# A change to a kernel

A Trainium2 kernel in Tile. Each change is traced through the code before it is run; then its result is given, and at the end why.

## The inputs

From the reference program:

~~~python
D_MODEL = 1024
BATCH = 1
SEQ = 2048
DEPTH = 1
GRID_W = 64
N_META = 16
NA_HEADS = 8
NA_HEAD_DIM = 64
NA_WIDTH = NA_HEADS * NA_HEAD_DIM
WIN_ROWS = 8
WIN_COLS = 16
DN_HEADS = 4
DN_KEY_DIM = 128
DN_VAL_DIM = 128
DN_QK_WIDTH = DN_HEADS * DN_KEY_DIM
DN_V_WIDTH = DN_HEADS * DN_VAL_DIM
CONV_W = 5
CHUNK = 64
MIX_WIDTH = NA_WIDTH + DN_V_WIDTH
D_FF = ((8 * D_MODEL + 3 * 256 - 1) // (3 * 256)) * 256
IN_SPLITS = (NA_WIDTH, NA_WIDTH, NA_WIDTH,
             DN_QK_WIDTH, DN_QK_WIDTH, DN_V_WIDTH, DN_V_WIDTH,
             2 * DN_HEADS, 2 * DN_HEADS)
IN_WIDTH = sum(IN_SPLITS)
EPS = 1e-6
NEG = -1e30
kernel_name = 'hybrid_natten_gated_deltanet_block'
_first_inputs = setup_inputs
_narrow_inputs = setup_inputs
~~~

The reference program's inputs, by name, type and shape:

~~~text
x: float32 [1, 2048, 1024]
meta_tokens: float32 [16, 1024]
g_mix: float32 [1, 1024]
w_in: float32 [1, 1024, 3600]
na_rel_bias: float32 [1, 8, 15, 31]
dn_conv_w: float32 [1, 5, 1536]
dn_a_log: float32 [1, 2, 4]
dn_dt_bias: float32 [1, 2, 4]
dn_norm_g: float32 [1, 128]
w_out: float32 [1, 1024, 1024]
g_ffn: float32 [1, 1024]
w_gate: float32 [1, 1024, 2816]
w_up: float32 [1, 1024, 2816]
w_down: float32 [1, 2816, 1024]
g_final: float32 [1024]
~~~

## The kernel

This version passes the check below. Parts that the changes do not touch are left out, as marked.

~~~python
from contextlib import ExitStack
import concourse.bass as bass
import concourse.tile as tile
from concourse import mybir
from concourse.masks import make_identity
from concourse._compat import with_exitstack
F32 = mybir.dt.float32
F32R = mybir.dt.float32r
I32 = mybir.dt.int32
AF = mybir.ActivationFunctionType
ALU = mybir.AluOpType
PSUM = bass.MemoryType.PSUM
DRAM = bass.MemoryType.DRAM
P = 128
NT = 2048
NM = 16
L = NT + NM
D = 1024
KB = 8
NTILE = 16
EPS = 1e-6
NEG = -1e30
HT = NT // 2
KEEP = 4
UCOL = (400, 384, 258)
def bc(ap, shape):
    return ap.to_broadcast(shape)
def rsqrt_small(nc, pool, out, a, tag):
    shape = list(a.shape)
    ii = pool.tile(shape, I32, name=tag + "_i")
    t = pool.tile(shape, F32, name=tag + "_t")
# ... lines 32 to 43 left out
    def __init__(self):
        self.q = []
        self.done = 0
    def add(self, gen, ready=lambda: True):
        self.q.append((gen, ready))
    def step(self, n=1):
        while n > 0 and self.q and self.q[0][1]():
            try:
                next(self.q[0][0])
                n -= 1
            except StopIteration:
                self.q.pop(0)
                self.done += 1
    def drain(self):
        while self.q:
            self.step(1)
def invert_lanes(nc, U, Y, T, n):
    nc.gpsimd.memset(Y, 0.0)
    nc.gpsimd.memset(Y.rearrange("p r i -> p (r i)")[:, 0:n * n:n + 1], 1.0)
    lanes = Y.shape[0]
    for j in range(n - 1):
        r, c = j + 1, n - 1 - j
        t = T[:, 0:r * c].rearrange("p (r c) -> p r c", c=c)
        nc.vector.tensor_tensor(t, bc(Y[:, 0:r, j:j + 1], [lanes, r, c]), bc(U[:, j:j + 1, j + 1:n], [lanes, r, c]), ALU.mult)
        nc.vector.tensor_tensor(Y[:, 0:r, j + 1:n], Y[:, 0:r, j + 1:n], t, ALU.subtract)
        if j % 4 == 3:
            yield
# ... lines 71 to 83 left out
def phase_a(tc, S, x, meta, g_mix_b, w_feat, w_nat0, w_nat, conv_w, a_log, dt_bias):
    nc = tc.nc
    with ExitStack() as es:
        upool = es.enter_context(tc.tile_pool(name="uT", bufs=1))
        wpool = es.enter_context(tc.tile_pool(name="wA", bufs=2))
        xp = es.enter_context(tc.tile_pool(name="xA", bufs=3))
        cv = es.enter_context(tc.tile_pool(name="cvA", bufs=2))
        sm = es.enter_context(tc.tile_pool(name="smA", bufs=2))
        pacc = es.enter_context(tc.tile_pool(name="pacc", bufs=3, space=PSUM))
        ptp = es.enter_context(tc.tile_pool(name="ptp", bufs=2, space=PSUM))
        Q = Ctx()
        Q.u = es.enter_context(tc.tile_pool(name="preU", bufs=1))
        Q.g = es.enter_context(tc.tile_pool(name="preG", bufs=1))
        Q.pp = es.enter_context(tc.tile_pool(name="prePS", bufs=3, space=PSUM))
        Q.xp = xp
        cw = sm.tile([P, 12, 5], F32, name="cw", bufs=1)
        gb = xp.tile([P, D], F32, name="gb", bufs=1)
        km = sm.tile([P, 4, NM], F32, name="km", bufs=1)
        U = Ctx()
        post, pre = Side(), Side()
        def split(hi, lo, src):
            raw = wpool.tile(list(src.shape), F32, name="raw")
            nc.sync.dma_start(raw, src)
            nc.scalar.copy(hi, raw)
            nc.gpsimd.tensor_tensor(lo, raw, hi, ALU.subtract)
        def load_feat(b):
            hl = wpool.tile([P, 2, KB, P], F32R, name="wf", bufs=3)
            for q in range(2):
                ks = slice(q * 4, q * 4 + 4)
                split(hl[:, 0, ks], hl[:, 1, ks], w_feat[b][:, ks])
            return hl
        def load_nat(src, n):
            hl = wpool.tile([P, 2, KB, 272], F32R, name="wn", bufs=1)
            for q in range(4):
                ks = slice(q * 2, q * 2 + 2)
                split(hl[:, 0, ks, 0:n], hl[:, 1, ks, 0:n], src[:, ks])
            return hl
        rsx = sm.tile([P, 20], F32, name="rsx", bufs=1)
        nc.gpsimd.memset(rsx, 1.0)
        def rcol(job, half):
            r0, np_, off, is_meta = job
            return 16 if is_meta else (r0 // P if np_ == P else (8 if half == 0 else 7))
        def load_x(job):
            r0, np_, off, is_meta = job
            if np_ == 2:
                xt = cv.tile([P, 9, P], F32, name="nat", bufs=1).rearrange("p a b -> p (a b)")[:, 0:D]
            else:
                xt = xp.tile([P, D], F32, name="xt")
            nc.sync.dma_start(xt[0:np_], meta if is_meta else x[r0:r0 + np_, :])
            return xt
        def square(job, xt, half):
            np_ = job[1]
            junk = xp.tile([P, D], mybir.dt.bfloat16, name="junk", bufs=1)
            c = rcol(job, half)
            nc.scalar.activation(junk[0:np_], xt[0:np_], AF.Square, accum_out=rsx[0:np_, c:c + 1])
        def finish_rs(c0, c1, np_):
            v = rsx[0:np_, c0:c1]
            ss = sm.tile([P, 20], F32, name="ssx")[0:np_, 0:c1 - c0]
            nc.vector.tensor_scalar(ss, v, 1.0 / D, EPS, op0=ALU.mult, op1=ALU.add)
            rsqrt_small(nc, sm, v, ss, f"rx{np_}_{c1 - c0}")
        def prep_rs():
            for ncol, jobs in half_plan(0, False):
                for job in jobs:
                    square(job, load_x(job), 0)
                    yield
            finish_rs(0, 8, P)
            finish_rs(16, 17, NM)
            yield
        def put(job, xt, ci, half, early=False):
# ... lines 153 to 160 left out
            for hf in range(2):
                pt = ptp.tile([P, 4, P], F32, name="tp")
# ... lines 163 to 168 left out
        def build(half, halo, known):
            U.plan = half_plan(half, halo)
            U.h, U.l = [], []
            for ci, (ncol, jobs) in enumerate(U.plan):
                U.h.append(upool.tile([P, KB, UCOL[ci]], F32R, name=f"uh{ci}"))
                U.l.append(upool.tile([P, KB, UCOL[ci]], F32R, name=f"ul{ci}"))
                if known:
                    with tc.high_priority(600):
                        for job in jobs:
                            put(job, load_x(job), ci, half)
                    continue
                xs = [(job, load_x(job)) for job in sorted(jobs, key=lambda j: -j[1])]
                if ci == 0:
                    nc.sync.dma_start(gb, bc(g_mix_b, [P, D]))
                    load(0)
                    nc.sync.dma_start(cw, conv_w)
                for job, xt in xs:
                    square(job, xt, half)
                cs = [rcol(job, half) for job in jobs]
                finish_rs(min(cs), max(cs) + 1, P)
                for n, (job, xt) in enumerate(xs):
                    put(job, xt, ci, half, n != 1)
        def tick(n_pre):
            post.step(2)
            pre.step(n_pre)
        units, W = [], {}
        def load(u):
            if u < len(units) and u not in W:
                kind, arg = units[u][0], units[u][1]
                W[u] = load_feat(arg) if kind == "f" else load_nat(*arg)
        def ahead(u):
            load(u)
            load(u + 1)
            if u + 2 < len(units) and units[u + 2][0] == "f":
                load(u + 2)
        def dense_feat(u, ci, c0, c1):
            hl = W[u]
            ps = pacc.tile([P, 512], F32, name="acc")
            i = 0
            for k in range(KB):
                for a, l in ((0, 0), (0, 1), (1, 0)):
                    nc.tensor.matmul(ps[:, 0:c1 - c0], hl[:, a, k, :], (U.h, U.l)[l][ci][:, k, c0:c1],
                                     start=(i == 0), stop=(i == 23))
                    i += 1
            return ps
        def run_feat(u, ci):
            kind, b, cols, evac, fin, n_pre = units[u]
            c0, c1 = cols[ci]
            evac(ci, dense_feat(u, ci, c0, c1))
            tick(n_pre)
            if ci == 2:
                fin()
                W.pop(u)
        def run_nat(u, ci):
            kind, (src, n), with_meta, evac, fin, n_pre = units[u]
            hl = W[u]
            for r0, np_, off, is_meta in U.plan[ci][1]:
                if np_ == 2 or (is_meta and not with_meta):
                    continue
                ps = pacc.tile([P, 512], F32, name="acc")
                i = 0
                for k in range(KB):
                    for a, l in ((0, 0), (1, 0), (0, 1)):
                        nc.tensor.matmul(ps[0:np_, 0:n], (U.h, U.l)[l][ci][:, k, off:off + np_], hl[:, a, k, 0:n],
                                         start=(i == 0), stop=(i == 23))
                        i += 1
                evac(r0 // P, np_, is_meta, ps)
                tick(n_pre)
            if ci == 2:
                W.pop(u)
        def run(u, ci):
            (run_feat if units[u][0] == "f" else run_nat)(u, ci)
        def evac_v(h0, off):
            def f(t, np_, is_meta, ps):
                if off:
                    nc.scalar.copy(S.ba_m[:, 0] if is_meta else S.ba[:, t, :], ps[0:np_, 0:16])
                vs = sm.tile([P, 256], F32, name="vs")
                nc.scalar.copy(vs[0:np_], ps[0:np_, off:off + 256])
                if is_meta:
                    vm = S.vm[h0:h0 + 4]
                    nc.sync.dma_start(vm.rearrange("h p d -> p h d"), vs[0:NM].rearrange("p (h d) -> p h d", h=4))
                    for hf in range(2):
                        for h in range(4):
                            nc.sync.dma_start(S.vx[hf, h0 + h, :, 40:42, :].rearrange("(o r) c d -> o r (c d)", o=4),
                                              bc(vm[h].rearrange("(o r c) d -> o r (c d)", o=1, c=2), [4, 8, P]))
                    return
                for r in range(2):
                    for hf in range(2):
                        s = r * 64 + hf * 24
                        nc.sync.dma_start(S.vx[hf, h0:h0 + 4, 2 * t + r, 0:40, :].rearrange("h c d -> c h d"),
                                          vs[s:s + 40].rearrange("p (h d) -> p h d", h=4))
            return f
        def evac_z(zi):
            def f(t, np_, is_meta, ps):
                zs = sm.tile([P, 256], F32, name="vs")
                nc.scalar.activation(zs, ps[:, 0:256], AF.Silu)
                nc.sync.dma_start(S.zx[t * P:(t + 1) * P, zi * 256:(zi + 1) * 256], zs)
            return f
        def dn_block(b, half, n_pre):
            kind, h = "kqv"[b // 4], b % 4
            T = HT + (NM if half == 0 else 0)
            st = Ctx()
            st.raw = None
            def evac(ci, ps):
                if st.raw is None:
                    st.raw = cv.tile([P, HT + NM + 4], F32, name="cr", bufs=3)
                    z = 0 if half == 0 else T + 2
                    nc.gpsimd.memset(st.raw[:, z:z + 2], 0.0)
                    st.pos = 2 if half == 0 else 0
                n = U.plan[ci][0]
                nc.scalar.copy(st.raw[:, st.pos:st.pos + n], ps[:, 0:n])
                st.pos += n
            def fin():
                raw = st.raw
                t = cv.tile([P, HT + NM], F32, name="ct")
                tt = t[:, 0:T]
                nc.scalar.activation(tt, raw[:, 0:T], AF.Copy, scale=cw[:, b, 0:1])
                for j in range(1, 5):
                    nc.vector.scalar_tensor_tensor(tt, raw[:, j:j + T], cw[:, b, j:j + 1], tt, op0=ALU.mult, op1=ALU.add)
                nc.scalar.activation(tt, tt, AF.Silu)
                post.add(post_conv(tc, S, cv, sm, ptp, kind, h, half, t))
            cols = [(0, n) for n, _ in half_plan(half, True)]
            return ("f", b, cols, evac, fin, n_pre)
        def na_k(hp, half, n_pre):
            st = Ctx()
            st.raw = None
            cols = [(0, 400 if half == 0 else 384), (0, 384), (0, 256)]
            def evac(ci, ps):
                if st.raw is None:
                    st.raw, st.pos = cv.tile([P, HT + NM + 4], F32, name="cr", bufs=3), 0
                n = cols[ci][1]
                nc.scalar.copy(st.raw[:, st.pos:st.pos + n], ps[:, 0:n])
                st.pos += n
            def fin():
                raw = st.raw
                o = 0
                if half == 0:
                    o = NM
                    nc.scalar.copy(km[:, hp], raw[:, 0:NM])
                grid = raw[:, o:o + HT].rearrange("p (r c) -> p r c", c=64)
                mv = bc(km[:, hp].rearrange("p (o r c) -> p o r c", o=1, c=2), [P, 2, 8, 2])
                for hf in range(2):
                    khl = cv.tile([P, 2, 16, 42], F32R, name="ct")
                    g = grid[:, :, hf * 24:hf * 24 + 40]
                    hm = khl[:, 0, :, 40:42].rearrange("p (o r) c -> p o r c", o=2)
                    lm = khl[:, 1, :, 40:42].rearrange("p (o r) c -> p o r c", o=2)
                    nc.scalar.copy(khl[:, 0, :, 0:40], g)
                    nc.scalar.copy(hm, mv)
                    nc.vector.tensor_tensor(khl[:, 1, :, 0:40], g, khl[:, 0, :, 0:40], ALU.subtract)
                    nc.vector.tensor_tensor(lm, mv, hm, ALU.subtract)
                    for a in range(2):
                        nc.sync.dma_start(S.kx[2 * hp + a, hf, :, half * 672:(half + 1) * 672].rearrange("(l d) n -> d l n", l=2),
                                          khl[a * 64:(a + 1) * 64].rearrange("p l r c -> p l (r c)").bitcast(F32))
            return ("f", 12 + hp, cols, evac, fin, n_pre)
        def na_q(hp, half, n_pre):
            st = Ctx()
            st.raw = None
            o = NM if half == 0 else 0
            cols = [(o, o + 384), (0, 384), (0, 256)]
            def evac(ci, ps):
                if st.raw is None:
                    st.raw = cv.tile([P, HT + NM + 4], F32, name="cr", bufs=3)
                qv = st.raw[:, 0:HT].rearrange("p (h r c) -> p h r c", h=2, c=32)
                r0, n = (0, 6, 12)[ci], (384, 384, 256)[ci]
                nc.scalar.activation(qv[:, :, r0:r0 + n // 64, :], ps[:, 0:n].rearrange("p (r h c) -> p h r c", h=2, c=32),
                                     AF.Copy, scale=0.125)
            def fin():
                for a in range(2):
                    nc.sync.dma_start(S.qx[2 * hp + a, :, :, half * 512:(half + 1) * 512].rearrange("f d n -> d f n"),
                                      st.raw[a * 64:(a + 1) * 64, 0:HT].rearrange("p (f n) -> p f n", f=2))
            return ("f", 16 + hp, cols, evac, fin, n_pre)
        n_pre = 2
        passes = []
        for half in (1, 0):
            us = [dn_block(b, half, n_pre) for b in (0, 4, 1, 5, 2, 6, 3, 7, 8, 9, 10, 11)]
            us.insert(1, ("n", (w_nat0, 272), True, evac_v(0, 16), None, n_pre))
            us.insert(3, ("n", (w_nat[0], 256), True, evac_v(4, 0), None, n_pre))
            passes.append(us)
        for half in (0, 1):
            us = [na_k(hp, half, n_pre) for hp in range(4)] + [na_q(hp, half, n_pre) for hp in range(4)]
            us.insert(1, ("n", (w_nat[1], 256), False, evac_z(0), None, n_pre))
            us.insert(3, ("n", (w_nat[2], 256), False, evac_z(1), None, n_pre))
            passes.append(us)
        for us in passes:
            units.extend(us)
        u0 = 0
        for pi, us in enumerate(passes):
            if pi == 0:
                build(1, True, False)
                post.add(prep_rs())
            elif pi == 1:
                build(0, True, True)
            elif pi == 3:
                build(1, False, True)
            n = len(us)
            groups = [[0, 1]] + [[i] for i in range(2, n - 2)] + [[n - 2, n - 1]]
            for gi, grp in enumerate(groups):
# ... lines 366 to 370 left out
                if gi == 0 and pi == 0:
# ... lines 372 to 374 left out
                if gi == 0 and pi == 1:
# ... lines 376 to 382 left out
def post_conv(tc, S, cv, sm, ptp, kind, h, half, t):
    nc = tc.nc
    o = NM if half == 0 else 0
    c0 = half * 8
    groups = [list(range(4)), list(range(4, 8))]
    if half == 0 and kind != "q":
        groups.append([8])
    def cols(i):
        return (0, NM) if i == 8 else (o + i * P, P)
    nat = cv.tile([P, 9, P], F32, name="nat", bufs=1) if kind != "q" else None
    if kind != "v":
        ss = sm.tile([P, 9], F32, name="kss")
        junk = sm.tile([P, P], mybir.dt.bfloat16, name="kjunk", bufs=1)
# ... lines 396 to 398 left out
    for g in groups:
        pt = ptp.tile([P, 4, P], F32, name="tp")
# ... lines 401 to 416 left out
    rs = sm.tile([P, 9], F32, name="krs")
    rsqrt_small(nc, sm, rs, ss, "kr")
    if kind == "q":
        nc.vector.tensor_scalar(S.rq[:, h, c0:c0 + 8], rs[:, 0:8], 128.0 ** -0.5, None, op0=ALU.mult)
        nc.sync.dma_start(S.dx[c0:c0 + 8, h, :, 1, :].rearrange("c p i -> p c i"), tv)
        return
    for g in groups:
        for tt in g:
            np_ = cols(tt)[1]
# ... lines 426 to 430 left out
    for g in groups:
        pt = ptp.tile([P, 4, P], F32, name="tp")
# ... lines 433 to 440 left out
def gates(tc, S, Q, half, a_log, dt_bias):
# ... lines 442 to 444 left out
    buf = Q.xp.tile([P, D], F32, name="xt")
    pos = [0]
    def carve(n):
        pos[0] += n
        return buf[:, pos[0] - n:pos[0]]
# ... lines 450 to 462 left out
    if half == 0:
        nc.gpsimd.memset(S.beta[:, :, 16:17], 0.0)
        jobs.append((NM, 8, 9, S.ba_m, S.beta[0:NM, :, 16:17]))
    for np_, a, b, src, beta in jobs:
        sl = (slice(0, np_), slice(None), slice(a, b))
        bsrc = src[:, :, 0:8].rearrange("p c d -> p d c")
        asrc = src[:, :, 8:16].rearrange("p c d -> p d c")
# ... lines 470 to 490 left out
    pg = Q.pp.tile([P, 512], F32, name="pp")
# ... lines 492 to 508 left out
    pt = Q.pp.tile([P, 512], F32, name="pp")
# ... lines 510 to 523 left out
def meta_state(tc, S, Q):
    nc = tc.nc
    buf = Q.xp.tile([P, D], F32, name="xt")
    kv = buf[0:NM].rearrange("p (h a d) -> p h a d", h=4, a=2)
    nc.sync.dma_start(kv, S.mnat.rearrange("h p a d -> p h a d"))
    ulf = Q.g.tile([P, 32, 32], F32, name="ul").rearrange("p a b -> p (a b)")
    mb = ulf[:, 256:512]
    def carve(i):
        return mb[:, i * 64:(i + 1) * 64].rearrange("p (h i) -> p h i", h=4)
    gb, kT, U, Y = carve(0), carve(1), carve(2), carve(3)
    gb, U, Y = gb[0:NM], U[0:NM], Y[0:NM]
    nc.sync.dma_start(gb, bc(S.growm.rearrange("(o h) i -> o h i", o=1), [NM, 4, NM]))
    nc.sync.dma_start(kT, S.mkT.rearrange("h p i -> p h i"))
    yield
    pk_ = Q.pp.tile([P, 512], F32, name="pp")
    pk = pk_[0:NM, 0:64].rearrange("p (h i) -> p h i", h=4)
    for h in range(4):
        nc.vector.tensor_scalar(gb[:, h], gb[:, h], S.gc[0:NM, h, 16:17], 0.0, op0=ALU.subtract, op1=ALU.min)
        nc.tensor.matmul(pk[:, h], kT[:, h], kT[:, h], start=True, stop=True)
    nc.scalar.activation(gb, gb, AF.Exp)
    yield
    for h in range(4):
        nc.vector.scalar_tensor_tensor(U[:, h], pk[:, h], S.beta[0:NM, h, 16:17], gb[:, h], op0=ALU.mult, op1=ALU.mult)
    nc.sync.dma_start(S.lm[0].rearrange("h r i -> r h i"), U)
    yield
    ul = ulf[0:4, 0:256].rearrange("p (b i) -> p b i", i=NM)
    yl = Q.g.tile([P, 32, 32], F32, name="yl")[0:4, 0:8].rearrange("p a (b i) -> p (a b) i", i=NM)
    tl = Q.g.tile([P, 256], F32, name="tl")[0:4]
    nc.sync.dma_start(ul, S.lm[0])
    yield
    yield from invert_lanes(nc, ul, yl, tl, NM)
    nc.sync.dma_start(S.lm[1], yl)
    yield
    nc.sync.dma_start(Y, S.lm[1].rearrange("h r i -> r h i"))
    yield
    pv_ = Q.pp.tile([P, 512], F32, name="pp")
    pv = pv_[0:NM].rearrange("p (h d) -> p h d", h=4)
    for h in range(4):
        nc.tensor.matmul(pv[:, h], Y[:, h], kv[:, h, 1], start=True, stop=True)
    yield
    for h in range(4):
        nc.vector.tensor_scalar(kv[:, h, 1], pv[:, h], S.bkd[0:NM, h, 16:17], None, op0=ALU.mult)
    ps = Q.pp.tile([P, 4, P], F32, name="pp")
    for h in range(4):
        nc.tensor.matmul(ps[:, h], kv[:, h, 0], kv[:, h, 1], start=True, stop=True)
    yield
    s0 = Q.g.tile([P, 32, 32], F32, name="yl").rearrange("p a b -> p (a b)")[:, 0:512]
    nc.scalar.copy(s0, ps.rearrange("p h d -> p (h d)"))
    nc.sync.dma_start(S.S0d, s0)
def pre_unit(tc, S, Q, hp, half):
# ... lines 574 to 576 left out
    U = [Q.u.tile([P, 16, P], F32, name=f"U{d}") for d in range(2)]
    kqs = Q.g.tile([P, 32, 32], F32, name="ul").rearrange("p (n c x) y -> p n c (x y)", n=2, c=4)
    rws = Q.g.tile([P, 32, 32], F32, name="yl").rearrange("p (n c x) y -> p n c (x y)", n=4, c=2)
    for a in range(2):
        h = 2 * hp + a
        for g in range(4):
# ... lines 583 to 592 left out
            E = []
            for e, d in ((0, 0), (1, 1), (2, 1)):
                ex = Q.g.tile([P, 2, P], F32, name=f"E{e}")
# ... lines 596 to 605 left out
            pk = Q.pp.tile([P, 2, 2, P], F32, name="pp")
# ... lines 607 to 614 left out
            for d in range(2):
                qd = Q.g.tile([P, 2, P], F32, name="qd", bufs=2)
# ... lines 617 to 624 left out
    ul = Q.g.tile([P, 32, 32], F32, name="ul")
    yl = Q.g.tile([P, 32, 32], F32, name="yl")
    tl = Q.g.tile([P, 256], F32, name="tl")
# ... lines 628 to 635 left out
    af = Q.u.tile([P, 16, 64], F32, name="af")
    ab = Q.u.tile([P, 16, 64], F32, name="ab")
# ... lines 638 to 640 left out
    def back(dst, v, d, q):
        nc.sync.dma_start(dst, lane[v, d, q].rearrange("c r i -> r c i"))
    back(af[0:32, :, 0:32], 2, 0, 0)
    back(af[64:96, :, 0:32], 2, 0, 2)
    for q in range(4):
        b = slice(q * 32, q * 32 + 32)
        back(mb[b, :, b], 2, 1, q)
    for q in range(4):
        b = slice(q * 32, q * 32 + 32)
        back(mf[b, :, b], 1, 0, q)
    back(af[32:64, :, 32:64], 2, 0, 1)
# ... lines 652 to 657 left out
    for d in range(2):
        M, A = U[d], (af, ab)[d]
        z = Q.pp.tile([P, 16, 32], F32, name="pp")
# ... lines 661 to 665 left out
        zs = Q.u.tile([P, 16, 32], F32, name="zs", bufs=2)
# ... lines 667 to 672 left out
        p = Q.pp.tile([P, 16, 32], F32, name="pp")
# ... lines 674 to 693 left out
        for hf in range(2):
            cs = slice(hf * 8, hf * 8 + 8)
            z = Q.pp.tile([P, 8, 64], F32, name="pp")
            for c in range(8):
                cc = hf * 8 + c
                nc.tensor.matmul(z[64:128, c], M[0:64, cc, 64:128], (A if d == 0 else M)[0:64, cc, 0:64], start=True, stop=True)
            zs = Q.u.tile([P, 8, 64], F32, name="zs", bufs=2)
# ... lines 701 to 704 left out
            p = Q.pp.tile([P, 8, 64], F32, name="pp")
# ... lines 706 to 718 left out
def phase_b(tc, S, W, rel, norm_g):
    nc = tc.nc
    LV = 5
    vd = [None]
    with ExitStack() as es:
        pool = lambda name, bufs, **k: es.enter_context(tc.tile_pool(name=name, bufs=bufs, reuse_waits="tile", **k))
        op = pool("b_o", 1)
        xp = pool("b_x", 2)
        sp = pool("b_s", 2)
        kp = pool("b_k", 2)
        ap_ = pool("b_a", 2)
        pa_ = pool("b_psS", 4, space=PSUM)
        pz_ = pool("b_psC", 4, space=PSUM)
        oacc = op.tile([P, 16, 4, P], F32, name="oacc")
        S.ng = op.tile([P, P], F32, name="ng")
        nc.sync.dma_start(S.ng, bc(norm_g, [P, P]))
        S.S0 = op.tile([P, 4, P], F32, name="S0")
        nc.sync.dma_start(S.S0.rearrange("p h d -> p (h d)"), S.S0d)
        heads = {}
        def att_at(i):
            blk, j = i // 16, i % 16
            if blk < 7:
                return blk * 2 + j // 8, blk % 2, j // 8, j % 8
            return 14 + (j // 4) % 2, 1, (j // 4) % 2, j % 4 + (4 if j < 8 else 0)
        def att_head(n):
            return n // 4 * 2 + n % 2, (n // 2) % 2
        def att_load(n):
            h, hf = att_head(n)
            kk = kp.tile([P, 1344], F32R, name="k")
            nc.sync.dma_start(kk.bitcast(F32), S.kx[h, hf])
            q1 = kp.tile([P, HT], F32R, name="q1")
            q2 = kp.tile([P, HT], F32R, name="q2")
            qr = kp.tile([P, HT], F32, name="qr", bufs=1)
            for d in range(2):
                nc.sync.dma_start(qr[d * 64:(d + 1) * 64], S.qx[h, hf])
            b = kp.tile([P, 2, 504], F32, name="b")
            for r in range(4):
                nc.sync.dma_start(b[r * 32:(r + 1) * 32], rel[h, hf, :, :, (3 - r) * 42:(15 - r) * 42])
            heads[n] = (kk, q1, q2, b, h, hf, qr)
        def att_split(n):
            kk, q1, q2, b, h, hf, qr = heads[n]
            nc.scalar.copy(q1, qr)
            nc.vector.tensor_tensor(q2, qr, q1, ALU.subtract)
        tiles = {}
        def att_geo(i):
            g = att_at(i)[3]
            r0 = min(max(4 * g - 4, 0), 24)
            nch, w = (3, 112) if g in (0, 7) else (4, 120)
            return g, r0 * 42, nch, w
        def att_v(i):
            g, k0, nch, w = att_geo(i)
            h, hf = att_head(att_at(i)[0])
            v = ap_.tile([120, 4, 64], F32, name="v", bufs=LV + 1)
            n = nch * w
            vd[0] = nc.sync.dma_start(v[0:w, 0:nch], S.vx[hf, h].rearrange("r c d -> (r c) d")[k0:k0 + n].rearrange("(p c) d -> p c d", c=nch))
            tiles[i] = Ctx()
            tiles[i].v = v
        def att_s(i):
            g, k0, nch, w = att_geo(i)
            n = nch * w
            t = tiles[i]
            kk, q1, q2, b, h, hf, qr = heads[att_at(i)[0]]
            ps = pa_.tile([P, 512], F32, name="y")
            gs = slice(g * P, (g + 1) * P)
            nc.tensor.matmul(ps[:, 0:n], q1[:, gs], kk[:, k0:k0 + n], start=True, stop=False)
            nc.tensor.matmul(ps[:, 0:n], q2[:, gs], kk[:, k0:k0 + n], start=False, stop=True)
            bias = b[:, 1, 168:504] if g == 0 else (b[:, 1, 0:336] if g == 7 else b[:, 0, 0:480])
            t.sb = ap_.tile([P, 480], F32, name="sb", bufs=3)
            t.mx = ap_.tile([P, 4], F32, name="mx", bufs=6)
            nc.vector.tensor_tensor_reduce(out=t.sb[:, 0:n], in0=ps[:, 0:n], in1=bias, scale=1.0, scalar=-3.0e38,
                                           op0=ALU.add, op1=ALU.max, accum_out=t.mx[:, 0:1])
            nc.gpsimd.tensor_scalar(t.mx[:, 1:2], t.mx[:, 0:1], -1.0, None, op0=ALU.mult)
            nc.scalar.activation(t.sb[:, 0:n], t.sb[:, 0:n], AF.Exp, bias=t.mx[:, 1:2], accum_out=t.mx[:, 2:3])
        def att_t(i):
            g, k0, nch, w = att_geo(i)
            t = tiles[i]
            pt = pa_.tile([P, 4, P], F32, name="y")
            for c in range(nch):
                nc.tensor.transpose(pt[0:w, c], t.sb[:, c:nch * w:nch], S.ident)
            t.pT = ap_.tile([120, 4, P], F32, name="pT")
            nc.scalar.copy(t.pT[0:w, 0:nch], pt[0:w, 0:nch])
        ys = [None, None]
        def att_o(i):
# ... lines 802 to 805 left out
            if a == 0 and g % 4 == 0:
                ys[up] = ap_.tile([P, 4, 2, 64], F32, name=f"ys{up}", bufs=1)
            po = pa_.tile([P, 64], F32, name="y")
# ... lines 809 to 811 left out
            nc.vector.tensor_scalar(ys[up][:, g % 4, a], po, t.mx[:, 3:4], None, op0=ALU.mult)
            if a == 1 and g % 4 == 3:
                y4 = S.y.rearrange("(g r f c) d -> f r c g d", r=4, f=2, c=32)
                for r in range(4):
                    nc.sync.dma_start(y4[hf, r, :, g - 3:g + 1, pair * P:(pair + 1) * P],
                                      ys[up][r * 32:(r + 1) * 32].rearrange("p g a d -> p g (a d)"))
        st = {}
# ... lines 819 to 822 left out
        def scan_load(s):
            for d in range(2):
                c = s if d == 0 else 15 - s
                if c not in dxt:
                    dxt[c] = W.tile([P, 4, 4, P], F32, name="w")
                    nc.sync.dma_start(dxt[c], S.dx[c].rearrange("h p a i -> p h a i"))
                xqt[d, c] = xp.tile([P, 4, 2, P], F32, name=f"xq{d}")
                nc.sync.dma_start(xqt[d, c], S.xq[d, c].rearrange("h p a i -> p h a i"))
        def geo(i):
            s, j = i // 8, i % 8
            h, d = j // 2, j % 2
            return s, h, d, (s if d == 0 else 15 - s)
        def scan_a(i):
            s, h, d, c = geo(i)
            ld = dxt[c][:, h]
            col = slice(c, c + 1)
            dh = d * 4 + h
            oc = oacc[:, c, h]
            S_ = st[h, d]
# ... lines 842 to 844 left out
            pa = pz_.tile([P, 2, P], F32, name="z")
            nc.tensor.matmul(pa[:, 0], ld[:, 0], S_, start=True, stop=True)
            nc.tensor.matmul(pa[:, 1], ld[:, 1], S_, start=True, stop=True)
            R = sp.tile([P, P], F32, name="R", bufs=3)
# ... lines 849 to 854 left out
        def scan_b(i):
            s, h, d, c = geo(i)
            col = slice(c, c + 1)
            dh = d * 4 + h
            pb = pz_.tile([P, P], F32, name="z")
            nc.tensor.matmul(pb, xqt[d, c][:, h, 0], sc[i], start=True, stop=True)
            vn = sp.tile([P, 2, P], F32, name="vn", bufs=3)
# ... lines 862 to 869 left out
        def scan_c(i):
            s, h, d, c = geo(i)
            col = slice(c, c + 1)
            dh = d * 4 + h
            vn = sc.pop(i)
            oc = oacc[:, c, h]
            pc = pz_.tile([P, 2, P], F32, name="z")
            if s < 15:
                nc.tensor.matmul(pc[:, 1], dxt[c][:, h, 2], vn[:, 1], start=True, stop=True)
                ns = sp.tile([P, P], F32, name=f"S{dh}")
# ... lines 880 to 890 left out
        def norm_load(s):
            N = Ctx()
            N.z = []
            for c in (s, 15 - s):
                z = sp.tile([P, 4, P], F32, name="z", bufs=2)
                nc.sync.dma_start(z, S.zx[c * P:(c + 1) * P, :].rearrange("p (h d) -> p h d", h=4))
                nc.gpsimd.tensor_tensor(z, z, bc(S.ng.rearrange("p (o d) -> p o d", o=1), [P, 4, P]), ALU.mult)
                N.z.append(z)
            return N
        def norm(s):
            N = norm_load(s)
            yield
            ss = sp.tile([P, 2, 4], F32, name="oss")
            f = sp.tile([P, 2, 4], F32, name="of")
            junk = sp.tile([P, P], F32, name="ojunk", bufs=1)
# ... lines 906 to 922 left out
        N = 128
        nq = Side()
        att_load(0)
        scan_load(0)
        att_split(0)
        for i in range(LV):
            att_v(i)
        att_s(0)
        for i in range(N + 3):
            if i % 8 == 0 and i + 8 < N:
                with tc.issue_after(vd[0].ins):
                    scan_load(i // 8 + 1)
            if (i % 8 == 1 and i < 112) or i == 112:
                with tc.issue_after(vd[0].ins):
                    att_load(15 if i == 112 else (i + 7) // 8)
            if (i % 8 == 5 and i < 112) or i == 114:
                att_split(15 if i == 114 else (i + 3) // 8)
            if 0 <= i - 1 < N:
                att_t(i - 1)
            if i < N:
                scan_a(i)
            if i + 1 < N:
                att_s(i + 1)
            if i + LV < N:
                att_v(i + LV)
            if 0 <= i - 1 < N:
                scan_b(i - 1)
# ... lines 950 to 962 left out
def phase_c(tc, S, st, W, x, w_out, g_ffn, w_gate, w_up, w_down, g_final, out):
    nc = tc.nc
    NFF = 22
    G = 2
    with ExitStack() as es:
        up = es.enter_context(tc.tile_pool(name="u2", bufs=2, reuse_waits="tile"))
        ap_ = es.enter_context(tc.tile_pool(name="accC", bufs=8, reuse_waits="tile"))
        sm = es.enter_context(tc.tile_pool(name="smC", bufs=4, reuse_waits="tile"))
        pg_ = es.enter_context(tc.tile_pool(name="pgC", bufs=2, space=PSUM))
        pd_ = es.enter_context(tc.tile_pool(name="pdC", bufs=2, space=PSUM))
        pt_ = es.enter_context(tc.tile_pool(name="ptC", bufs=2, space=PSUM))
        def rstd(src, junk, tag):
            ss = sm.tile([P, 1], F32, name="ss")
            rs = sm.tile([P, 1], F32, name="rs")
            nc.scalar.activation(junk, src, AF.Square, accum_out=ss)
            nc.vector.tensor_scalar(ss, ss, 1.0 / D, EPS, op0=ALU.mult, op1=ALU.add)
            rsqrt_small(nc, sm, rs, ss, tag)
            return rs
        def split_T(src, dh, dl):
            for hf in range(2):
                pt = pt_.tile([P, 4, P], F32, name="tp")
                for q in range(4):
                    k = hf * 4 + q
                    nc.tensor.transpose(pt[:, q], src[:, k * P:(k + 1) * P], S.ident)
                ks = slice(hf * 4, hf * 4 + 4)
                nc.scalar.copy(dh[:, ks], pt)
                nc.vector.tensor_tensor(dl[:, ks], pt, dh[:, ks], ALU.subtract)
        def new_u2():
            return [(up.tile([P, KB, 512], F32R, name="u2h"), up.tile([P, KB, 512], F32R, name="u2l")) for _ in range(2)]
        def put_u2(u2, j, src):
            uh, ul = u2[j // 4]
            o = slice((j % 4) * P, (j % 4 + 1) * P)
            for hf in range(2):
                pt = pt_.tile([P, 4, P], F32, name="tp")
                for q in range(4):
                    k = hf * 4 + q
                    nc.tensor.transpose(pt[:, q], src[:, k * P:(k + 1) * P], S.ident)
                for q in range(4):
                    k = hf * 4 + q
                    nc.scalar.activation(uh[:, k, o], pt[:, q], AF.Copy, scale=gf[:, k:k + 1])
                    nc.vector.scalar_tensor_tensor(ul[:, k, o], pt[:, q], gf[:, k:k + 1], uh[:, k, o], op0=ALU.mult, op1=ALU.subtract)
        def split(hl, src):
            raw = st.tile(list(src.shape), F32, name="yu")
            nc.sync.dma_start(raw, src)
            nc.scalar.copy(hl[:, 0], raw)
            nc.vector.tensor_tensor(hl[:, 1], raw, hl[:, 0], ALU.subtract)
            return hl
        gf = sm.tile([P, KB], F32, name="gf", bufs=1)
        nc.sync.dma_start(gf, g_ffn)
        u2 = new_u2()
        acc = {}
        with tc.tile_pool(name="oC", bufs=2, side="right", reuse_waits="tile") as op:
            wo = [split(W.tile([P, 2, D], F32R, name="w"), w_out[:, k]) for k in range(KB)]
            order = list(range(8, 16)) + list(range(8))
            yT, hs, us = {}, {}, {}
            def load(j):
                rows = slice(order[j] * P, (order[j] + 1) * P)
                yt = st.tile([P, D], F32, name="yu")
                nc.sync.dma_start(yt, S.y[rows, :])
                h1 = ap_.tile([P, D], F32, name="h1")
                nc.sync.dma_start(h1, x[rows, :])
                yT[j], hs[j] = yt, h1
            def trans(j):
                yh = op.tile([P, KB, P], F32R, name="yh")
                yl = op.tile([P, KB, P], F32R, name="yl")
                split_T(yT[j], yh, yl)
                yT[j] = (yh, yl)
            def project(j):
                yh, yl = yT.pop(j)
                for hf in range(2):
                    cs = slice(hf * 512, hf * 512 + 512)
                    ps = pd_.tile([P, 512], F32, name="pd")
                    i = 0
                    for k in range(KB):
                        for a, b in ((0, 0), (0, 1), (1, 0)):
                            nc.tensor.matmul(ps, (yh, yl)[a][:, k], wo[k][:, b, cs], start=(i == 0), stop=(i == 23))
                            i += 1
                    nc.vector.tensor_tensor(hs[j][:, cs], ps, hs[j][:, cs], ALU.add)
            def norm(j):
                u = op.tile([P, D], F32, name="u")
                rs = rstd(hs[j], u, "r1")
                nc.vector.tensor_scalar(u, hs[j], rs, None, op0=ALU.mult)
                us[j] = u
            def finish(j):
                t = order[j]
                rows = slice(t * P, (t + 1) * P)
                u, h1 = us.pop(j), hs.pop(j)
                if t >= 8:
                    nc.sync.dma_start(S.h1[rows, :], h1)
                    nc.sync.dma_start(S.u2[rows, :], u)
                else:
                    acc[t] = h1
                    put_u2(u2, t, u)
            load(0)
# ... lines 1057 to 1069 left out
        with tc.tile_pool(name="fC", bufs=4, reuse_waits="tile") as fp, tc.tile_pool(name="f2C", bufs=3, reuse_waits="tile") as f2:
            gl = fp.tile([P, D], F32, name="gvec", bufs=1)
            nc.sync.dma_start(gl, bc(g_final, [P, D]))
            for blk in range(2):
                if blk == 1:
                    u2 = new_u2()
                    for j in range(8):
                        rows = slice((8 + j) * P, (9 + j) * P)
                        with tc.high_priority(400):
                            u = st.tile([P, D], F32, name="yu")
                            nc.sync.dma_start(u, S.u2[rows, :])
                        with tc.high_priority(400):
                            put_u2(u2, j, u)
                        h1 = ap_.tile([P, D], F32, name="h1")
                        nc.sync.dma_start(h1, S.h1[rows, :])
                        acc[8 + j] = h1
                for gi in range(NFF // G):
                    hT, wd = [], []
                    for j in range(G):
                        f = gi * G + j
                        wg = split(W.tile([P, 2, KB, P], F32R, name="w"), w_gate[f])
                        wu = split(W.tile([P, 2, KB, P], F32R, name="w"), w_up[f])
                        wd.append(split(W.tile([P, 2, D], F32R, name="w"), w_down[f]))
                        ht = f2.tile([P, 2, 1024], F32R, name="hT")
                        hT.append(ht)
                        for ch in range(2):
                            pgu = []
                            for w, nm in ((wg, "pg"), (wu, "pu")):
                                ps = pg_.tile([P, 512], F32, name=nm)
                                i = 0
                                for k in range(KB):
                                    for a, b in ((0, 0), (0, 1), (1, 0)):
                                        nc.tensor.matmul(ps, w[:, a, k], u2[ch][b][:, k], start=(i == 0), stop=(i == 23))
                                        i += 1
                                pgu.append(ps)
                            sg = fp.tile([P, 512], F32, name="sg", bufs=2)
                            nc.scalar.activation(sg, pgu[0], AF.Silu)
                            nc.vector.tensor_tensor(sg, pgu[1], sg, ALU.mult)
                            cs = slice(ch * 512, ch * 512 + 512)
                            nc.scalar.copy(ht[:, 0, cs], sg)
                            nc.vector.tensor_tensor(ht[:, 1, cs], sg, ht[:, 0, cs], ALU.subtract)
                    for j8 in range(8):
                        a_ = acc[blk * 8 + j8]
                        ts_ = slice(j8 * P, (j8 + 1) * P)
                        for hf in range(2):
                            cs = slice(hf * 512, hf * 512 + 512)
                            ps = pd_.tile([P, 512], F32, name="pd")
                            i = 0
# ... lines 1118 to 1122 left out
                        if gi == NFF // G - 1:
                            t = blk * 8 + j8
                            rs = rstd(a_, st.tile([P, D], F32, name="yu"), "rf")
                            nc.vector.scalar_tensor_tensor(a_, a_, rs, gl, op0=ALU.mult, op1=ALU.mult)
                            nc.sync.dma_start(out[t * P:(t + 1) * P, :], a_)
def scratch(tc, es):
    S = Ctx()
    nc = tc.nc
    dp = es.enter_context(tc.tile_pool(name="dram", bufs=1, space=DRAM))
    S.kx = dp.tile([8, 2, P, 1344], F32, name="kx")
    S.qx = dp.tile([8, 2, 64, HT], F32, name="qx")
    S.vx = dp.tile([2, 8, 32, 42, 64], F32, name="vx")
    S.vm = dp.tile([8, NM, 64], F32, name="vm")
    S.zx = dp.tile([NT, 512], F32, name="zx")
    S.dx = dp.tile([16, 4, P, 4, P], F32, name="dx")
    S.xq = dp.tile([2, 16, 4, P, 2, P], F32, name="xq")
    S.mnat = dp.tile([4, NM, 2, P], F32, name="mnat")
    S.S0d = dp.tile([P, 4 * P], F32, name="S0d")
    S.mkT = dp.tile([4, P, NM], F32, name="mkT")
    S.y = dp.tile([NT, D], F32, name="y")
    S.h1 = dp.tile([NT, D], F32, name="h1d")
    S.u2 = dp.tile([NT, D], F32, name="u2d")
    S.grow = dp.tile([2, 8, 8, P], F32, name="grow")
    S.growm = dp.tile([4, NM], F32, name="growm")
    S.lm = dp.tile([2, 4, NM, NM], F32, name="lm")
    S.lane = [dp.tile([3, 2, 4, 16, 32, 32], F32, name=f"lane{h}") for h in range(4)]
    cp = es.enter_context(tc.tile_pool(name="const", bufs=1))
    S.ident = cp.tile([P, P], F32, name="ident")
    make_identity(nc, S.ident)
    return S
def scratch_ab(tc, S, es):
    cp = es.enter_context(tc.tile_pool(name="constAB", bufs=1))
    S.ba = cp.tile([P, NTILE, 16], F32, name="ba")
    S.ba_m = cp.tile([NM, 1, 16], F32, name="ba_m")
    S.rq = cp.tile([P, 4, NTILE], F32, name="rq")
    for n in ("beta", "gc", "neg_eg", "eg", "kd", "bkd", "cd"):
        setattr(S, n, cp.tile([P, 8, 17], F32, name=n))
# ... lines 1160 to 1162 left out
    for hf in range(2):
# ... lines 1164 to 1175 left out
def layout(i):
# ... lines 1177 to 1182 left out
    feat = np.concatenate([w[:, 2048:2560], w[:, 1536:2048], w[:, 2560:3072], w[:, 512:1024], w[:, 0:512]], 1)
    o["w_feat"] = feat.reshape(KB, P, 20, P).transpose(2, 1, 0, 3)
    n0 = np.concatenate([w[:, 3584:3600], w[:, 1024:1280]], 1)
    o["w_nat0"] = n0.reshape(KB, P, 272).transpose(1, 0, 2)
    n1 = np.concatenate([w[:, 1280:1536], w[:, 3072:3584]], 1)
    o["w_nat"] = n1.reshape(KB, P, 3, 256).transpose(2, 1, 0, 3)
    c = i["dn_conv_w"][0]
    c = np.concatenate([c[:, 512:1024], c[:, 0:512], c[:, 1024:1536]], 1)
    o["w_out"] = i["w_out"][0].reshape(KB, P, D).transpose(1, 0, 2)
    o["g_ffn"] = i["g_ffn"].reshape(KB, P).T
    o["g_final"] = i["g_final"].reshape(1, D)
    for n in ("w_gate", "w_up"):
        o[n] = i[n][0].reshape(KB, P, 22, P).transpose(2, 1, 0, 3)
    o["w_down"] = i["w_down"][0].reshape(22, P, D)
    o["rel"] = rel_layout(i["na_rel_bias"][0])
# ... lines 1198 to 1202 left out
_ARGS = ("x", "meta", "g_mix", "w_feat", "w_nat0", "w_nat", "conv_w", "rel", "a_log", "dt_bias", "norm_g",
         "w_out", "g_ffn", "w_gate", "w_up", "w_down", "g_final")
@with_exitstack
def block_kernel(ctx: ExitStack, tc: tile.TileContext, x, meta, g_mix, w_feat, w_nat0, w_nat, conv_w, rel, a_log,
                 dt_bias, norm_g, w_out, g_ffn, w_gate, w_up, w_down, g_final, out):
    S = scratch(tc, ctx)
    with ExitStack() as es:
        scratch_ab(tc, S, es)
        phase_a(tc, S, x, meta, g_mix, w_feat, w_nat0, w_nat, conv_w, a_log, dt_bias)
        st = ctx.enter_context(tc.tile_pool(name="stC", bufs=3, side="right"))
        W = ctx.enter_context(tc.tile_pool(name="W", bufs=2 * KEEP, side="right", reuse_waits="tile"))
        phase_b(tc, S, W, rel, norm_g)
    phase_c(tc, S, st, W, x, w_out, g_ffn, w_gate, w_up, w_down, g_final, out)
def kernel(**inputs):
    import numpy as _np
    import concourse.bacc as _bacc
    from concourse.bass_utils import run_bass_kernel_spmd as _run
    nc = _bacc.Bacc("TRN2", target_bir_lowering=False, num_devices=1)
    lay = layout({k: _np.asarray(v) for k, v in inputs.items()})
    arrays, args = {}, []
    for name in _ARGS:
        a = _np.ascontiguousarray(lay[name])
        arrays[f"in_{name}_dram"] = a
        args.append(nc.dram_tensor(f"in_{name}_dram", a.shape, mybir.dt.from_np(a.dtype), kind="ExternalInput").ap())
    args.append(nc.dram_tensor("out_0_dram", (NT, D), F32, kind="ExternalOutput").ap())
    with tile.TileContext(nc, schedule_with_timeline_sim=True) as tc:
        block_kernel(tc, *args)
    r = _run(nc, [arrays], core_ids=[0])
    return r.results[0]["out_0_dram"].reshape(1, NT, D)
~~~

## The check

Each version is built for the chip and then run in the instruction-level simulator with its race detector on. The run must end, and the outputs must be finite and agree with the reference within bounds. A version can fail by a data race, a semaphore race, a deadlock, NaN or inf, wrong values, a read of memory that it has not written, or a refusal by the build. The simulator fills memory that was never written with NaN and refuses most reads of bytes that still belong to an earlier tile. Tile gives a tile its slot at its first write; tiles of one tag take their slots in the order in which the code first writes them, while other ready work may be reordered; a deadlock over slots is found when the kernel is built. The race detector takes semaphore waits and drains, with what follows from them, as order. Queue order serves between TensorE's matmuls and transposes, except in the row-tile case below; on another engine it does not order a compute instruction's write after an earlier compute instruction's read, whatever the distance. It also counts as data races, when nothing orders them, two engines on one PSUM bank and 32-partition quadrant, reads included; two matmuls from different row tiles of one tiling mode into one bank and quadrant; and two Pool instructions in which different Q7 cores both read or both write the same 16 partitions, the cores being counted from each operand's start partition. A wait on an engine's compute instruction covers its earlier compute instructions. Most reads of SBUF or PSUM bytes last written under another tensor's name are refused, padding included.

## Change 1, to the kernel above

~~~diff
--- before.py
+++ after.py
@@ -341,13 +341,13 @@
         passes = []
         for half in (1, 0):
             us = [dn_block(b, half, n_pre) for b in (0, 4, 1, 5, 2, 6, 3, 7, 8, 9, 10, 11)]
-            us.insert(1, ("n", (w_nat0, 272), True, evac_v(0, 16), None, n_pre))
-            us.insert(3, ("n", (w_nat[0], 256), True, evac_v(4, 0), None, n_pre))
+            us.insert(2, ("n", (w_nat0, 272), True, evac_v(0, 16), None, n_pre))
+            us.append(("n", (w_nat[0], 256), True, evac_v(4, 0), None, n_pre))
             passes.append(us)
         for half in (0, 1):
             us = [na_k(hp, half, n_pre) for hp in range(4)] + [na_q(hp, half, n_pre) for hp in range(4)]
-            us.insert(1, ("n", (w_nat[1], 256), False, evac_z(0), None, n_pre))
-            us.insert(3, ("n", (w_nat[2], 256), False, evac_z(1), None, n_pre))
+            us.insert(2, ("n", (w_nat[1], 256), False, evac_z(0), None, n_pre))
+            us.append(("n", (w_nat[2], 256), False, evac_z(1), None, n_pre))
             passes.append(us)
         for us in passes:
             units.extend(us)
@@ -361,18 +361,18 @@
             elif pi == 3:
                 build(1, False, True)
             n = len(us)
-            groups = [[0, 1]] + [[i] for i in range(2, n - 2)] + [[n - 2, n - 1]]
+            groups = [[0, 1]] + [[i] for i in range(2, n)]
             for gi, grp in enumerate(groups):
                 for i in grp:
                     ahead(u0 + i)
                 for ci in range(3):
                     for i in grp:
                         run(u0 + i, ci)
-                if gi == 0 and pi == 0:
+                if gi == 1 and pi == 0:
                     pre.add(gates(tc, S, Q, 1, a_log, dt_bias))
                     pre.add(pre_unit(tc, S, Q, 0, 1), lambda: post.done >= 5)
                     pre.add(pre_unit(tc, S, Q, 1, 1), lambda: post.done >= 9)
-                if gi == 0 and pi == 1:
+                if gi == 1 and pi == 1:
                     pre.add(gates(tc, S, Q, 0, a_log, dt_bias))
                     pre.add(pre_unit(tc, S, Q, 0, 0), lambda: post.done >= 17)
                     pre.add(meta_state(tc, S, Q), lambda: post.done >= 25)
@@ -744,13 +744,13 @@
             return n // 4 * 2 + n % 2, (n // 2) % 2
         def att_load(n):
             h, hf = att_head(n)
-            kk = kp.tile([P, 1344], F32R, name="k")
-            nc.sync.dma_start(kk.bitcast(F32), S.kx[h, hf])
             q1 = kp.tile([P, HT], F32R, name="q1")
             q2 = kp.tile([P, HT], F32R, name="q2")
             qr = kp.tile([P, HT], F32, name="qr", bufs=1)
             for d in range(2):
                 nc.sync.dma_start(qr[d * 64:(d + 1) * 64], S.qx[h, hf])
+            kk = kp.tile([P, 1344], F32R, name="k")
+            nc.sync.dma_start(kk.bitcast(F32), S.kx[h, hf])
             b = kp.tile([P, 2, 504], F32, name="b")
             for r in range(4):
                 nc.sync.dma_start(b[r * 32:(r + 1) * 32], rel[h, hf, :, :, (3 - r) * 42:(15 - r) * 42])
@@ -923,9 +923,10 @@
         N = 128
         nq = Side()
         att_load(0)
+        att_split(0)
+        att_v(0)
         scan_load(0)
-        att_split(0)
-        for i in range(LV):
+        for i in range(1, LV):
             att_v(i)
         att_s(0)
         for i in range(N + 3):
@@ -1045,14 +1046,17 @@
                 us[j] = u
             def finish(j):
                 t = order[j]
-                rows = slice(t * P, (t + 1) * P)
                 u, h1 = us.pop(j), hs.pop(j)
+                if j == 8:
+                    u2[:] = new_u2()
+                put_u2(u2, t % 8, u)
                 if t >= 8:
-                    nc.sync.dma_start(S.h1[rows, :], h1)
-                    nc.sync.dma_start(S.u2[rows, :], u)
+                    nc.sync.dma_start(S.h1[t * P:(t + 1) * P, :], h1)
+                    o = slice((t % 4) * P, (t % 4 + 1) * P)
+                    for a in range(2):
+                        nc.sync.dma_start(S.u2[t // 4 - 2, a, :, :, o], u2[t // 4 - 2][a][:, :, o].bitcast(F32))
                 else:
                     acc[t] = h1
-                    put_u2(u2, t, u)
             load(0)
             load(1)
             trans(0)
@@ -1073,15 +1077,12 @@
             for blk in range(2):
                 if blk == 1:
                     u2 = new_u2()
+                    for ch in range(2):
+                        for a in range(2):
+                            nc.sync.dma_start(u2[ch][a].bitcast(F32), S.u2[ch, a])
                     for j in range(8):
-                        rows = slice((8 + j) * P, (9 + j) * P)
-                        with tc.high_priority(400):
-                            u = st.tile([P, D], F32, name="yu")
-                            nc.sync.dma_start(u, S.u2[rows, :])
-                        with tc.high_priority(400):
-                            put_u2(u2, j, u)
                         h1 = ap_.tile([P, D], F32, name="h1")
-                        nc.sync.dma_start(h1, S.h1[rows, :])
+                        nc.sync.dma_start(h1, S.h1[(8 + j) * P:(9 + j) * P, :])
                         acc[8 + j] = h1
                 for gi in range(NFF // G):
                     hT, wd = [], []
@@ -1141,7 +1142,7 @@
     S.mkT = dp.tile([4, P, NM], F32, name="mkT")
     S.y = dp.tile([NT, D], F32, name="y")
     S.h1 = dp.tile([NT, D], F32, name="h1d")
-    S.u2 = dp.tile([NT, D], F32, name="u2d")
+    S.u2 = dp.tile([2, 2, P, KB, 512], F32, name="u2d")
     S.grow = dp.tile([2, 8, 8, P], F32, name="grow")
     S.growm = dp.tile([4, NM], F32, name="growm")
     S.lm = dp.tile([2, 4, NM, NM], F32, name="lm")
~~~

### Trace

1. Hunks in order.
 - Passes: the "n" units move from indices 1 and 3 to index 2 and the end. This touches `W`, tags "wf" (3), "wn" (1), "raw" (2), and the order of writes to `S.ba`, `S.vx`, `S.zx`.
 - Groups: the last pair is split, and the `pre.add` calls move from `gi == 0` to `gi == 1`.
 - `att_load`: the `kk` tile and its DMA move behind `qr`.
 - Start of phase B: `att_split(0)` and `att_v(0)` move before `scan_load(0)`.
 - `finish`: `put_u2` now runs for all 16 tiles, `u2[:] = new_u2()` runs at j == 8, and slices of u2 go to `S.u2`.
 - Block 1: four DMAs reload u2, and the "yu" loads and the second `put_u2` go.
 - `S.u2` becomes `[2, 2, P, KB, 512]`.

2. Does each unit find its weights? In pass 0 the kinds are f f n f ... f n, 14 units. `build` has already loaded 0 and `ahead(0)` adds 1; unit 2 is "n", so the third branch skips it. `ahead(1)` loads 2 into "wn" and 3 into "wf". "wf" then holds 0, 1, 3, exactly three, and all of 0 and 1 are run before 4 is loaded by `ahead(2)`. Middle: `ahead(5)` has 5, 6, 7. `ahead(12)` loads 13 into "wn", whose former holder, unit 2, has had its last matmul, and loads 14 as "f".

3. Pass boundary: `ahead(13)` loads 15, so "wf" holds 14 and 15 plus the finished 12. In pass 1, `ahead(15)` loads 16 into "wn" and 17 into "wf". Unit 13's matmuls come earlier in code and depend on nothing of unit 16; unit 12's slot is free. The shared "raw" tag is taken in the same code order, so a wait of wn(16) on unit 13 holds up only later weights. Passes 2 and 3 have 10 units each, "n" at 30, 37, 40, 47. `ahead(46)` stops at 48 because of `u2 < len(units)`-style bounds in `load` and `ahead`. No cycle over weights.

4. Do the groups cover everything? `[[0, 1]] + [[i] for i in range(2, n)]` gives 0..13 or 0..9, each once. `run_feat` and `run_nat` pop at ci == 2, once per unit.

5. Is `S.ba` written before `gates` reads it? `evac_v(0, 16)` writes `S.ba[:, t, :]` in unit 2, which is group gi = 1. `pre.add(gates(...))` now stands behind group 1, so the generator cannot be stepped before. In pass 1 `S.ba_m` is written by the meta job of the same unit, again before. Had the condition stayed at gi == 0, this would break; it was moved along.

6. Are the `post.done` thresholds still right? The dn order 0, 4, 1, 5, ... is untouched. done = 1 is `prep_rs`, 5 is heads 0 and 1, 9 all k and q, 13 a full pass, 17 and 25 likewise in pass 1. The counts are unchanged.

7. Backlog of `post` and the two "ct" slots: group 0 of pass 0 ticks six times, 12 steps. `prep_rs` has 8 + 1 jobs and a last yield, 10 steps if the left-out `half_plan` gives those jobs. Tick 6 ends it and starts block 0's `post_conv`. Both "ct" slots are then taken by units 0 and 1. Unit 2 ticks 8 times, 16 steps, before unit 3's `fin` wants a third "ct". The yields of `post_conv` are left out, but blocks in the middle get 6 steps each, so 24 steps (18 plus unit 3's 6) stand before the third `ct`.

8. Could `build(0, True, True)` lock with a half-run `post_conv` over "nat" (1 buffer) and "tp" (2)? The halo job takes "nat". Before, the last `fin` came directly ahead of the build; now unit 13's 8 jobs give 16 more steps after the last `fin`, so the backlog at the build is smaller. That direction lowers the risk. `prep_rs` has long ended, so `rsx` for half 0 is filled.

9. `uh`/`ul` (1 buffer): unit 13 is the last reader of pass 0's tiles and is traced before the build. `S.vx` heads 4 to 7 and `S.zx` are now written at the end of their passes, still ahead of phase B in code, and Tile tracks those DRAM tiles.

10. `att_load`: `heads[n]` still gets all seven names. Each tag keeps its own order across n; "k" and "qr" are independent. `att_split(0)` reads `qr`, written by two DMAs, 64 partitions each, all 128. `vd[0]` is set by `att_v(0)` before the first `issue_after(vd[0].ins)`. The "w" tag of `scan_load` keeps its order.

11. `finish`, j = 0: t = 8, `t % 8` = 0, `put_u2` writes `u2[0]`, columns 0:128. The DMA takes `t // 4 - 2` = 0 and o = 0:128, the same tile and columns. j = 5: t = 13, `put_u2` index 5 writes `u2[1]`, columns 128:256; the DMA has 13 // 4 - 2 = 1, o = 128:256. j = 7: t = 15, `u2[1]`, 384:512. Shapes are `[128, 8, 128]` on both sides, F32 on both through `bitcast`, so no cast on the sync queue. Runs are 512 B; 128 partitions × 8 runs is far below 65,535 per engine.

12. j = 8: t = 0. `u2[:] = ...` mutates the closure's list, so no local binding arises. The new tiles are the third and fourth of each tag with bufs = 2. The third is first written by j = 8 and waits for tile 0's DMAs from t = 8..11; the fourth at j = 12 waits for t = 12..15. Those DMAs need no "tp" tile and no later work. Does a waiting `put_u2` block what it waits for through "tp"? No: the DMAs' own producers took their "tp" tiles earlier. The calls of `finish` lie in left-out lines; the list order of `order` suggests j rising.

13. Block 0 reads `u2[ch][b][:, k]`, ch 0 and 1, holding t = 0..7 complete, with `acc[0..7]`. Block 1: `new_u2()` rebinds; four DMAs fill `[128, 8, 512]` wholly from `S.u2[ch, a]`. Who wrote those bytes? For each ch four t values give four column blocks, a = 0 and 1: all 512 columns. The writes are through the `S.u2` tile, so the read waits. The Trainium skill's page "DMA: Bandwidth & Descriptors" says a dependent DMA must wait on the first one's completion semaphore; Tile puts that wait on the DRAM tile's dependence.

14. Are values equal? Before, `u` was stored and later scaled by `gf` and split; now the scaled split pair is stored bit for bit. `gf` is loaded before. F32R matmul operands filled by a bitcast DMA hold values that ACT and DVE had already written as F32R, as `kk` does from `khl`.

15. `h1` tag, 8 buffers: t >= 8 tiles are released after the `S.h1` DMA, t < 8 stay in `acc`, and block 1's eight follow one by one as block 0's outputs go out. "u" (2 buffers in `op`) is now read by transposes instead of a DMA and is released after them. `rows` is no longer used in `finish`. SBUF footprint does not grow; only DRAM does, from 8 MiB to 8 MiB (2·2·128·8·512·4 = 8,388,608 B·2).

16. The last figure needs care: 2·2·128·8·512 = 2,097,152 elements, 8 MiB, and NT·D is also 2,097,152. No growth at all.

17. Weighing: no fault found. The riskiest new access is the reuse of the u2 slots at j == 8 against the outgoing DMAs, closed by the tile release over all accessors, with `S.u2[t // 4 - 2, a, :, :, o]` covering every byte read later. What remains open is the left-out yield structure in phase A, where the new order leaves less backlog at the build. The forecast is that the version passes.

Verdict before the run: it passes the check (chance of passing: 87 in 100).

### Result

The version passed the check.

## Why change 1 passed

A near version read memory that it had not written, or went out of bounds:

~~~text
RuntimeError: Attempt to read data for sbuf tensor ba_88 (id: 7) accessed memory that's partially uninitialized
~~~

From that version to this one:

~~~diff
--- before.py
+++ after.py
@@ -369,9 +369,9 @@
                     for i in grp:
                         run(u0 + i, ci)
-                if gi == 0 and pi == 0:
+                if gi == 1 and pi == 0:
                     pre.add(gates(tc, S, Q, 1, a_log, dt_bias))
                     pre.add(pre_unit(tc, S, Q, 0, 1), lambda: post.done >= 5)
                     pre.add(pre_unit(tc, S, Q, 1, 1), lambda: post.done >= 9)
-                if gi == 0 and pi == 1:
+                if gi == 1 and pi == 1:
                     pre.add(gates(tc, S, Q, 0, a_log, dt_bias))
                     pre.add(pre_unit(tc, S, Q, 0, 0), lambda: post.done >= 17)
~~~

`gates` reads `S.ba`, and the only writer of `S.ba` in the printed code is `evac_v(0, 16)`, through `nc.scalar.copy(S.ba_m[:, 0] if is_meta else S.ba[:, t, :], ps[0:np_, 0:16])`. The change moves that unit from index 1 to index 2 of its pass, so out of group 0 and into group 1. Had `gates` stayed on `gi == 0`, it would be queued before the unit runs. `run_nat` calls `tick(n_pre)` after each row tile, and `pre.step(n_pre)` would then advance `gates` when only the first of that half's eight tiles of `S.ba` had been filled.

The near version does that, and its message names `ba_88`, "partially uninitialized". The exact read is likely one of those through `bsrc` or `asrc`; the first lines of `gates` are not printed. With `if gi == 1 and pi == 0:` the `pre.add` follows the whole loop over group 1, so every tile of the half is written first. The line for `pi == 1` guards `S.ba_m` and the other half's columns alike.

The rule is from the code and the message: Tile orders a read after writes already traced and cannot order it after a write traced later. The `u2` spill is sound too: its four column blocks per `ch`, for both `a`, cover all that block 1 reloads.

On a chip. No chip run of this version is shown, and a pass in the simulator leaves that open.

The trace in hindsight. The forecast was right. Step 5 decided it: it said that leaving the condition at `gi == 0` "would break", which the near version's run confirms. Step 3 quotes "`u2 < len(units)`-style bounds"; the printed bound is `u + 2 < len(units)`. Step 9 is partly false: "`S.zx` are now written at the end of their passes" holds only for `evac_z(1)`; `evac_z(0)` stands at index 2. Step 15 is false in "only DRAM does" and "8,388,608 B·2": the tile is 2,097,152 elements, 8,388,608 B, as before; step 16 corrects it. Steps 7, 8 and 12 leaned on left-out lines, namely the yields of `post_conv`, the `half_plan` jobs and the calls of `finish`; the pass settles that no deadlock arises there. Step 17 names the `u2` slots as the riskiest access, while the near run points at `S.ba`.

To carry over. When a producing unit moves to a later group, check that the point where its consumer generator is queued moves behind it as well, since a generator stepped between tiles can be traced before the writes it needs.
